# A change to a kernel

A Trainium2 kernel in Tile. Each change is traced through the code before it is run; then its result is given, and at the end why.

## The inputs

From the reference program:

~~~python
D_MODEL = 1024
BATCH = 1
SEQ = 256
DEPTH = 1
GRID_W = 64
CTX_LEN = 256
N_HEADS = 4
D_KEY = D_MODEL // 2
D_VAL = D_MODEL
HEAD_K = D_KEY // N_HEADS
HEAD_V = D_VAL // N_HEADS
DECAY_RANK = 16
DECAY_TAU = 16.0
CHUNK = 64
D_CONV = D_MODEL
CONV_W = 3
D_FF = ((-(-8 * D_MODEL // 3)) + 255) // 256 * 256
EPS = 1e-6
IN_SPLITS = (D_KEY, D_KEY, D_VAL, D_VAL, 2 * DECAY_RANK, D_CONV, D_CONV, D_CONV, D_MODEL, D_MODEL)
N_IN = sum(IN_SPLITS)
Q_BLOCK = 128
D_FF_2 = 2816
FFN_RES_WEIGHT = 0.5
ADA_SUBLAYERS = 3
ADA_WIDTH = ADA_SUBLAYERS * 3 * D_MODEL
MLA_HEADS = 8
MLA_Q_RANK = 256
MLA_KV_RANK = 128
MLA_NOPE = 64
MLA_ROPE = 32
MLA_V = 64
ROPE_THETA = 10000.0
CA_HEADS = 8
CA_HEAD_DIM = 64
CA_LEFT_CHUNKS = 8
CA_BAND = CA_LEFT_CHUNKS + 1
MAX_REL_DIST = 256
CA_WIDTH = CA_HEADS * CA_HEAD_DIM
MLA_OUT_WIDTH = MLA_HEADS * MLA_V
W_IN_COLS = MLA_Q_RANK + MLA_KV_RANK + MLA_ROPE + 3 * CA_WIDTH + 2 * D_MODEL
NEG_INF = -1e30
_drawn_inputs = setup_inputs
def setup_inputs(seed=0):
    out = dict(first_inputs(seed))
    for name, value in second_inputs(seed + 1).items():
        if name != "x":
            out[name + "_2"] = value
    return out
def setup_inputs(seed=0):
    import zlib
    import numpy as np
    out = dict(_drawn_inputs(seed))
    spreads = {}
    factors = {'ctx': 2.909,
     'c_ctx': 4.092,
     'b_ada': 4.261,
     'g_mix': 6.292,
     'w_dec_up': 3.168,
     'b_dec': 38.377,
     'g_head': 64.0,
     'g_ffn': 29.118,
     'g_final': 2.794,
     'mla_q_norm_2': 8.0,
     'mla_kv_norm_2': 3.252,
     'rel_bias_2': 4.617,
     'ffn2_norm_2': 3.999}
    for name, (base, spread) in spreads.items():
        noise = np.random.default_rng([zlib.crc32(name.encode()), seed]).standard_normal(out[name].shape)
        drawn = base * np.exp(spread * noise) if base else spread * noise
        out[name] = __import__('jax').numpy.asarray(drawn.astype(out[name].dtype))
    for name, factor in factors.items():
        out[name] = (out[name] * factor).astype(out[name].dtype)
    return out
~~~

## The kernel

This version passes the check below. Parts that the changes do not touch are left out, as marked.

~~~python
from contextlib import ExitStack
import numpy as np
import concourse.bass as bass
import concourse.tile as tile
from concourse import mybir
from concourse.masks import make_identity
from concourse._compat import with_exitstack
F32 = mybir.dt.float32
F32R = mybir.dt.float32r
BF16 = mybir.dt.bfloat16
I32 = mybir.dt.int32
U8 = mybir.dt.uint8
# ... lines 13 to 15 left out
PSUM = bass.MemoryType.PSUM
P = 128
D = 1024
KT = 8
T = 256
NB = 2
F = 2816
FT = F // P
EPS = 1e-6
NPAGES = 14
RECENT = 16
SPARE = 8
HALVES = (slice(0, 512), slice(512, D))
# ... lines 29 to 39 stand in the diff
R_C, R_CC, R_C2, R_GMIX, R_BADA, R_GFFN, R_END = 0, 8, 16, 24, 32, 48, 56
R_ADA, R_WCONV, R_BDEC, R_QN, R_KVN, R_N1, R_MIXN, R_N2, R_END2 = 0, 64, 88, 96, 98, 99, 107, 115, 123
def flat(ap):
    return ap.rearrange("p a b -> p (a b)")
class Buf:
    def __init__(self, ap, page, off, size):
        self.ap, self.page, self.off, self.size = ap, page, off, size
class Page:
    def __init__(self, tile_, kind):
        self.tile, self.kind = tile_, kind
        self.free = [(8, 0, -1000)]
    def take(self, size, piece):
        z, off, stamp = piece
        self.free.remove(piece)
        while z > size:
            z //= 2
            self.free.append((z, off + z, stamp))
        return off
    def give(self, off, size, stamp):
# ... lines 59 to 66 left out
        self.free.append((size, off, stamp))
class Arena:
    def __init__(self, pool, n):
        self.pool, self.n, self.open, self.clock, self.spare = pool, n, [], 0, 0
    def get(self, *dims, dt=F32):
        n = 1
        for d in dims:
            n *= d
        size = 1
        while size * 256 < n:
            size *= 2
        self.clock += 1
        found = [(self.clock - p[2] < RECENT, p[0], p[2], i) for i, pg in enumerate(self.open)
                 if pg.kind == dt for p in pg.free if p[0] >= size]
        best = min(found, default=None)
        if best is None or (best[0] and len(self.open) < self.n - self.spare):
            assert len(self.open) < self.n, "arena is full"
            pg = Page(self.pool.tile([P, 2048], dt, tag="page", name="page"), dt)
            self.open.append(pg)
            piece = pg.free[0]
        else:
            pg = self.open[best[3]]
            piece = next(p for p in pg.free if p[0] == best[1] and p[2] == best[2])
        off = pg.take(size, piece)
        ap = pg.tile[:, off * 256:off * 256 + n]
        if len(dims) == 2:
            ap = ap.rearrange("p (a b) -> p a b", a=dims[0])
        elif len(dims) == 3:
            ap = ap.rearrange("p (a b c) -> p a b c", a=dims[0], b=dims[1])
        return Buf(ap, pg, off, size)
    def put(self, *bufs):
        for b in bufs:
            b.page.give(b.off, b.size, self.clock)
            if b.page.free[0][0] == 8:
                self.open.remove(b.page)
# ... lines 102 to 108 stand in the diff
    wrp = ctx.enter_context(tc.tile_pool(name="wrp", bufs=3))
    whp = ctx.enter_context(tc.tile_pool(name="whp", bufs=4))
    wlp = ctx.enter_context(tc.tile_pool(name="wlp", bufs=4))
    pgp = ctx.enter_context(tc.tile_pool(name="pgp", bufs=NPAGES))
    smp = ctx.enter_context(tc.tile_pool(name="smp", bufs=24))
    pa = ctx.enter_context(tc.tile_pool(name="pa", bufs=5, space=PSUM))
    pt = ctx.enter_context(tc.tile_pool(name="pt", bufs=3, space=PSUM))
    ar = Arena(pgp, NPAGES)
    def acc_bank():
        return pa.tile([P, 512], F32, tag="a", name="a")
    def tmp_bank():
        return pt.tile([P, 512], F32, tag="t", name="t")
    def small(n):
# ... lines 122 to 138 stand in the diff
            x_in[m, t] = ar.get(D)
            SP.dma_start(x_in[m, t].ap, I[("x", "ctx")[m]][t * P:(t + 1) * P, :])
    raws = {}
    def load_raws(q):
        for which in (1, 0):
            c0 = (1 - which) * D + q * 256
            raws[which, q] = b = ar.get(KT, 256)
            SP.dma_start(b.ap, I["w_ada"][:, c0:c0 + 256].rearrange("(k p) c -> p k c", p=P))
    wdec = ar.get(2, 512)
# ... lines 148 to 159 stand in the diff
    ps = tmp_bank()
    TE.transpose(ps[:, :R_END], rows1[:R_END, :], ident[:R_END, :R_END])
    V.tensor_copy(v1, ps[:, :R_END])
    def vcol2(r, n=1):
        return v2[:, r:r + n]
    cs1 = const.tile([P, KT, 32], F32, tag="cs1", name="cs1")
    V.memset(cs1, 0.0)
    S.activation(cs1[:, :, 0:1], v1[:, R_C:R_C + 8].unsqueeze(2), AF.Silu)
    S.activation(cs1[:, :, 1:2], v1[:, R_CC:R_CC + 8].unsqueeze(2), AF.Silu)
    cs2 = const.tile([P, KT], F32, tag="cs2", name="cs2")
    S.activation(cs2, v1[:, R_C2:R_C2 + 8], AF.Silu)
    def vcol(r, n=1):
        return v1[:, r:r + n]
    def rstd_of(ss, n, inv):
        ms = small(n)
        V.tensor_scalar(ms, ss, inv, EPS, op0=ALU.mult, op1=ALU.add)
        r = small(n)
        G.tensor_tensor(r, ms, mhalf[:, :n], op=ALU.pow)
        return r
    def normed(src):
        xn = ar.get(D)
        ss = small(1)
        S.activation(xn.ap, src, AF.Square, accum_out=ss)
        r = rstd_of(ss, 1, 1.0 / D)
        V.tensor_scalar(xn.ap[:, :512], src[:, :512], r, None, op0=ALU.mult)
        S.activation(xn.ap[:, 512:], src[:, 512:], AF.Copy, scale=r)
        return xn
    class Act:
        def __init__(self, nk):
            self.h, self.l = ar.get(nk, T, dt=F32R), ar.get(nk, T, dt=F32R)
# ... lines 190 to 192 left out
        def hs(self, k, sl):
            return self.H[:, k, sl]
        def ls(self, k, sl):
            return self.L[:, k, sl]
    TS = [slice(0, P), slice(P, 2 * P)]
    ALLT = slice(0, T)
    def norm_mod_T(src, t, AB, act):
        xn = normed(src)
        for g in range(2):
            ps = tmp_bank().rearrange("p (a b) -> p a b", a=4)
            hf = ar.get(4, P)
            for j in range(4):
                k = 4 * g + j
                TE.transpose(ps[:, j, :], xn.ap[:, k * P:(k + 1) * P], ident)
            if HF == 2:
                for j in range(4):
                    k = 4 * g + j
                    S.activation(hf.ap[:, j, :], ps[:, j, :], AF.Identity,
                                 bias=AB[:, 1, k:k + 1], scale=AB[:, 0, k:k + 1])
                S.copy(act.H[:, 4 * g:4 * g + 4, TS[t]], hf.ap)
            elif HF == 3:
                for jj in (0, 2):
                    for j in (jj, jj + 1):
                        k = 4 * g + j
                        S.activation(hf.ap[:, j, :], ps[:, j, :], AF.Identity,
                                     bias=AB[:, 1, k:k + 1], scale=AB[:, 0, k:k + 1])
                    S.copy(act.H[:, 4 * g + jj:4 * g + jj + 2, TS[t]], hf.ap[:, jj:jj + 2])
# ... lines 220 to 241 left out
    class Slab:
# ... lines 243 to 247 left out
        def split(self):
            raw, nk = self.raw, self.nk
            n = raw.shape[1]
            hi = whp.tile([P, 2048], F32R, tag="hi", name="hi")[:, :n]
            S.copy(hi, raw)
            lo = wlp.tile([P, 2048], F32R, tag="lo", name="lo")[:, :n]
            V.tensor_sub(lo, raw, f_(hi))
            self.H = hi.rearrange("p (k c) -> p k c", k=nk)
            self.L = lo.rearrange("p (k c) -> p k c", k=nk)
# ... lines 257 to 308 left out
        TE.matmul(ps, lhsT=xh, rhs=wh, start=start, stop=False)
        TE.matmul(ps, lhsT=xh, rhs=wl, start=False, stop=False)
        TE.matmul(ps, lhsT=xl, rhs=wh, start=False, stop=stop)
# ... lines 312 to 314 left out
        TE.matmul(ps, lhsT=wh, rhs=xh, start=start, stop=False)
        TE.matmul(ps, lhsT=wh, rhs=xl, start=False, stop=False)
        TE.matmul(ps, lhsT=wl, rhs=xh, start=False, stop=stop)
    def proj_cols(act, w, c0, m):
        slab = take(w, 0, KT, c0, m * P)
        ps = acc_bank().rearrange("p (a b) -> p a b", a=2)
        for i in range(m):
            for k in range(KT):
                mm_col(ps[:, i, :], act, k, slab, k, slice(i * P, (i + 1) * P),
                       start=(i == 0 and k == 0), stop=(i == m - 1 and k == KT - 1))
        return ps
    def proj_tok_slab(pss, act, w, r0, c0, n):
        s = take(w, r0, 4, c0, n)
        for kk in range(4):
            for t in range(NB):
                k = s.k0 + kk
                mm_tok(pss[t][:, :n], act, k, t, s, kk, slice(0, n), k == 0, k == KT - 1)
    def proj_tok(act, w, c0, n):
        pss = [acc_bank() for _ in range(NB)]
# ... lines 334 to 336 left out
    def dense_out(act_of, nk, w, hold, done, name, last=False):
# ... lines 338 to 346 left out
        for t in range(NB):
            for c in range(2):
                pss[t][c] = acc_bank()
        for i in range(ns):
# ... lines 351 to 354 left out
            else:
                go(s, 0)
                slabs.append(s)
# ... lines 358 to 368 left out
    def ada_acc(w, c0, cs):
        acc = ar.get(512)
        for half in range(2):
            rb = ar.get(4, 512)
            raw = rb.ap
            r0 = half * 512
            SP.dma_start(raw, w[r0:r0 + 512, c0:c0 + 512].rearrange("(k p) c -> p k c", p=P))
            for kk in range(4):
                k = half * 4 + kk
                if k == 0:
                    V.tensor_scalar(acc.ap, raw[:, kk, :], cs[:, k:k + 1], None, op0=ALU.mult)
                else:
                    V.scalar_tensor_tensor(acc.ap, raw[:, kk, :], cs[:, k:k + 1], acc.ap,
# ... lines 382 to 387 stand in the diff
        acc = ada_acc(w, c0 + half * 512, cs)
        brow = ar.get(512)
        r = (c0 + half * 512) // P
# ... lines 391 to 423 stand in the diff
        for half in range(2):
            jobs[name].append(lambda half=half: ada_vec(w, c_sh, cs, half, AB, 1, b_sh, None))
            jobs[name].append(lambda half=half: ada_vec(w, c_sc, cs, half, AB, 0, b_sc, gcol))
    gate = {}
    def gate_jobs(name, w, b, c0, cs, scale):
# ... lines 429 to 432 left out
        jobs[name] = [lambda half=half: ada_gate(w, b, c0, cs, half, gate_of, scale)
                      for half in range(2)]
# ... lines 435 to 439 left out
    def made_all(*names):
        assert not pending and not any(jobs[n] for n in names)
    def at(point, age=2):
        clock[0] += age
        flush(AGE)
        for _ in range(POINTS.count(point)):
            if queue:
                pending.append((clock[0], jobs[queue.pop(0)].pop(0)()))
    AB_f0, AB_f1, AB_m2, AB_f2 = (ab_tile(i) for i in range(4))
    wa, wa2, b1, b2 = I["w_ada"], I["w_ada_2"], I["b_ada"], I["b_ada_2"]
    vec_jobs("f0", wa, 3 * D, 4 * D, cs1v, AB_f0, vcol2(R_ADA, 8), vcol2(R_ADA + 8, 8),
             vcol(R_GFFN, 8))
    vec_jobs("f1", wa2, 0, D, cs2, AB_f1, vcol2(R_ADA + 16, 8), vcol2(R_ADA + 24, 8), vcol2(R_N1, 8))
    vec_jobs("m2", wa2, 3 * D, 4 * D, cs2, AB_m2, vcol2(R_ADA + 32, 8), vcol2(R_ADA + 40, 8),
             vcol2(R_MIXN, 8))
    vec_jobs("f2", wa2, 6 * D, 7 * D, cs2, AB_f2, vcol2(R_ADA + 48, 8), vcol2(R_ADA + 56, 8),
             vcol2(R_N2, 8))
    gate_jobs("gt1", wa, b1, 2 * D, cs1v, 1.0)
    gate_jobs("gt2", wa, b1, 5 * D, cs1v, 1.0)
    gate_jobs("g1", wa2, b2, 2 * D, cs2, 0.5)
    gate_jobs("g2", wa2, b2, 5 * D, cs2, 1.0)
    gate_jobs("g3", wa2, b2, 8 * D, cs2, 0.5)
    AB1 = [const.tile([P, 2, KT], F32, tag=f"abs{m}", name=f"abs{m}") for m in range(2)]
    xT = [ar.get(KT, T), ar.get(KT, T)]
    def start_norm(m):
        for t in range(NB):
            x, junk = x_in[m, t].ap, flat(xT[m].ap)[:, t * D:(t + 1) * D]
            ss = small(1)
            S.activation(junk, x, AF.Square, accum_out=ss)
            r = rstd_of(ss, 1, 1.0 / D)
            V.tensor_scalar(x, x, r, None, op0=ALU.mult)
    def start_transpose(m):
        for t in range(NB):
            for g in range(2):
                ps = tmp_bank().rearrange("p (a b) -> p a b", a=4)
                for j in range(4):
                    k = 4 * g + j
                    TE.transpose(ps[:, j, :], x_in[m, t].ap[:, k * P:(k + 1) * P], ident)
                (V.tensor_copy if g else S.copy)(xT[m].ap[:, 4 * g:4 * g + 4, TS[t]], ps)
            ar.put(x_in[m, t])
    def start_gemv(q):
        ps = acc_bank()
        for i, which in enumerate((1, 0)):
            rb = raws[which, q]
            for s in range(2):
                for g in range(4):
                    TE.matmul(ps[32 * g:32 * g + 32, i * 256:i * 256 + 256],
                              lhsT=cs1[:, 4 * s + g, :], rhs=rb.ap[:, 4 * s + g, :],
                              start=(s == 0), stop=(s == 1), tile_position=(0, 32 * g))
            ar.put(rb)
        S.copy(ev.ap, ps)
    def start_ab(q):
        hs = slice(q * 2, q * 2 + 2)
        pv = tmp_bank()[:, 0:8].rearrange("p (a b) -> p a b", a=4)
        for j in range(4):
            TE.matmul(pv[:, j, :], lhsT=ev.ap[:, j * P:(j + 1) * P], rhs=sel,
                      start=True, stop=True)
        for m in range(2):
            V.tensor_add(AB1[m][:, 1, hs], pv[:, 0:2, m], vcol(R_BADA + 2 * q, 2))
            tmp = small(2)
            V.tensor_add(tmp, pv[:, 2:4, m], vcol(R_BADA + 8 + 2 * q, 2))
            V.scalar_tensor_tensor(AB1[m][:, 0, hs], tmp, 1.0, vcol(R_GMIX + 2 * q, 2),
                                   op0=ALU.add, op1=ALU.mult)
    def start_modulate(q, ms=(0, 1)):
        for m in ms:
            for k in (2 * q, 2 * q + 1):
                S.activation(hT[m].H[:, k, :], xT[m].ap[:, k, :], AF.Identity,
                             bias=AB1[m][:, 1, k:k + 1], scale=AB1[m][:, 0, k:k + 1])
                V.tensor_scalar(xT[m].ap[:, k, :], xT[m].ap[:, k, :], AB1[m][:, 0, k:k + 1],
# ... lines 509 to 524 stand in the diff
                r0 = 32 * g + 16 * d
                SP.dma_start(wdec.ap[r0:r0 + 16, d, :], I["w_dec_up"][d])
    with tc.manual_schedule(engines={ENG.PE, ENG.Activation, ENG.DVE}):
        slabs = []
        def load_k(q):
            if q:
                load_raws(q)
            slabs.append(Slab("w_in", q * 256, 2, C_K, 512))
# ... lines 533 to 536 left out
        psk = [acc_bank().rearrange("p (a b) -> p a b", a=2) for _ in range(4)]
        def k_tile(k, ms=(0, 1)):
            w = slabs[k // 2]
            for m in ms:
                for i, (wp, xp) in enumerate(((w.H, hT[m].H), (w.H, hT[m].L), (w.L, hT[m].H))):
                    for h in range(4):
                        TE.matmul(psk[h][:, m, :], lhsT=wp[:, k % 2, h * P:(h + 1) * P],
# ... lines 544 to 547 left out
        slabs[0].split()
        start_gemv(0)
        start_ab(0)
        hT = [Act(KT), Act(KT)]
# ... lines 552 to 561 left out
        slabs[1].split()
# ... lines 563 to 566 left out
        slabs[2].split()
# ... lines 568 to 573 left out
        slabs[3].split()
# ... lines 575 to 578 left out
        wdd = ar.get(KT, 32)
        late_loads()
        k_tile(5, (1,))
        k_tile(6)
        k_tile(7)
    kT = [ar.get(4, T), ar.get(4, T)]
    for h in range(4):
        S.copy(kT[1].ap[:, h, :], psk[h][:, 1, :])
        V.tensor_copy(kT[0].ap[:, h, :], psk[h][:, 0, :])
# ... lines 588 to 601 stand in the diff
    ar.put(rows1b, rows2b, ev)
    ddT = ar.get(2, T)
    V.tensor_copy(ddT.ap, psd)
    ar.put(wdd)
    ar.put(*xT)
    ar.spare = SPARE
    msk = const.tile([P, 2, NB, P], U8, tag="msk", name="msk")
    mf = ar.get(2, P)
    G.memset(mf.ap, 1.0)
    G.affine_select(out=mf.ap[:, 0, :], in_=mf.ap[:, 0, :], compare_op=ALU.is_ge, fill=0.0,
                    base=0, pattern=[[1, P]], channel_multiplier=-1)
    G.affine_select(out=mf.ap[:, 1, :], in_=mf.ap[:, 1, :], compare_op=ALU.is_ge, fill=0.0,
                    base=0, pattern=[[-1, P]], channel_multiplier=1)
    G.memset(mf.ap[0:64, :, 64:128], 0.0)
    G.memset(mf.ap[64:128, :, 0:64], 0.0)
    for d in range(2):
        G.tensor_copy(msk[:, d], mf.ap[:, d:d + 1, :].to_broadcast([P, NB, P]))
    ar.put(mf)
    rst = []
    for d in range(2):
        b = ar.get(4, 64)
        G.memset(b.ap, 1.0)
        G.memset(b.ap[:, :, 63 * d:63 * d + 1], 0.0)
# ... lines 625 to 632 stand in the diff
    laT, kdc, S0, head = {}, {}, {}, {}
    def hcols(h):
        return slice(h * T, (h + 1) * T)
    def gla_decay(hs):
        tms = {}
        with tc.manual_schedule(engines={mybir.EngineType.Activation}):
            gla_decay_(hs, tms)
    def gla_decay_(hs, tms):
        for h in hs:
            for d in range(2):
                psz = tmp_bank()
                TE.matmul(psz, lhsT=wdec.ap[:, d, h * P:(h + 1) * P], rhs=flat(ddT.ap),
                          start=True, stop=True)
                bd = vcol2(R_BDEC + d * 4 + h)
                tm, mn = ar.get(512), ar.get(512)
                S.activation(tm.ap, psz, AF.Abs, bias=bd)
                V.tensor_scalar(mn.ap, psz, bd, 0.0, op0=ALU.add, op1=ALU.min)
                S.activation(tm.ap, tm.ap, AF.Exp, scale=-1.0)
                tms[d, h] = tm, mn
        for tm, _ in tms.values():
            S.activation(tm.ap, tm.ap, AF.Ln, bias=1.0)
        for (d, h), (tm, mn) in tms.items():
            laT[d, h], E = ar.get(T), ar.get(T)
            V.tensor_sub(laT[d, h].ap, mn.ap[:, T:], tm.ap[:, T:])
            V.tensor_sub(tm.ap[:, :T], mn.ap[:, :T], tm.ap[:, :T])
# ... lines 658 to 668 stand in the diff
            kdc[d, h] = E
            ar.put(tm, mn)
    def gla_context(h):
        ps = tmp_bank().rearrange("p (a b) -> p a b", a=4)
        for d in range(2):
            for t in range(NB):
                TE.transpose(ps[:, 2 * d + t, :], kdc[d, h].ap[:, TS[t]], ident)
        kc = ar.get(4, P)
        S.copy(kc.ap, ps)
        ps = tmp_bank().rearrange("p (a b) -> p a b", a=2)
        for d in range(2):
            ar.put(kdc[d, h])
            for t in range(NB):
                TE.matmul(ps[:, d, :], lhsT=kc.ap[:, 2 * d + t, :], rhs=vt[1].ap[:, t, hcols(h)],
                          start=(d == 0 and t == 0), stop=(d == 1 and t == 1))
        for d in range(2):
            S0[d, h] = ar.get(T)
            S.copy(S0[d, h].ap, ps[:, d, :])
        ar.put(kc)
    def gla_factors(h):
        g = head[h] = {}
        for d in range(2):
            e4, e1, e2, kd = (ar.get(4, 64) for _ in range(4))
            b3 = e4.ap
            rev = (lambda a: a) if d == 0 else (lambda a: a[:, ::-1])
            V.tensor_tensor_scan(rev(flat(b3)), rev(flat(rst[d].ap)), rev(laT[d, h].ap), 0.0,
                                 op0=ALU.mult, op1=ALU.add)
# ... lines 696 to 698 left out
            V.tensor_tensor(e2.ap, b3, b3[:, :, mid:mid + 1].to_broadcast([P, 4, 64]),
                            op=ALU.subtract)
            V.tensor_tensor(kd.ap, b3[:, :, last:last + 1].to_broadcast([P, 4, 64]), b3,
# ... lines 702 to 705 left out
            dec = small(4)
# ... lines 707 to 709 left out
            for e, z in ((e1, q2), (e2, k2), (kd, k2), (e4, q2)):
                V.tensor_mul(flat(e.ap), flat(e.ap), z)
            g[d] = e1, e2, kd, e4, dec
    def gla_scores(h):
        g = head[h]
        psT = tmp_bank().rearrange("p (a b) -> p a b", a=4)
        for d in range(2):
            for t in range(NB):
                TE.transpose(psT[:, 2 * d + t, :], flat(g[d][2].ap)[:, TS[t]], ident)
        g["kds"] = kds = ar.get(4, P)
        S.copy(kds.ap, psT)
        psf = tmp_bank()
        TE.matmul(psf, lhsT=zero[:, :P], rhs=zero, start=True, stop=False)
        pss = psf.rearrange("p (d a b) -> p d a b", d=2, a=2)
        for d in range(2):
            e1, e2 = flat(g[d][0].ap), flat(g[d][1].ap)
            for t in range(NB):
                for c in range(4):
                    j0, c0 = 32 * c, 64 * (c // 2)
                    i0, i1 = (c0, c0 + 64) if c % 2 == d else (j0, j0 + 32)
                    TE.matmul(pss[j0:j0 + 32, d, t, i0:i1],
                              lhsT=e2[:, t * P + j0:t * P + j0 + 32],
                              rhs=e1[:, t * P + i0:t * P + i1],
                              start=False, stop=(d == 1 and t == 1), tile_position=(0, j0))
        g["sm"] = sm = ar.get(2, NB, P)
        G.memset(sm.ap, 0.0)
        V.copy_predicated(sm.ap, msk, pss)
        V.tensor_add(sm.ap[:, 0], sm.ap[:, 0], sm.ap[:, 1])
        for d in range(2):
# ... lines 739 to 760 stand in the diff
        for t in range(NB):
            po = tmp_bank()[:, 0:T]
            TE.matmul(po, lhsT=g["sm"].ap[:, 0, t, :], rhs=vt[0].ap[:, t, hcols(h)],
                      start=True, stop=False)
            for d in range(2):
                for i in range(2):
                    n = 2 * t + i
                    TE.matmul(po[64 * i:64 * i + 64, :], lhsT=g[d][3].ap[:, n, :],
                              rhs=g["St"][d][n].ap, start=False, stop=(d == 1))
            S.copy(o_all.ap[:, t, hcols(h)], po)
            junk = ar.get(T)
            S.activation(junk.ap, po, AF.Square, accum_out=oss[:, t * 4 + h:t * 4 + h + 1])
            ar.put(junk)
        ar.put(g["sm"], g[0][3], g[1][3], *g["St"][0].values(), *g["St"][1].values())
    for c in range(2):
        pss = [acc_bank() for _ in range(4)]
        for r in (0, 512):
            s = take("w_in", r, 4, C_V + c * 512, 512)
            at(f"v{2 * c + r // 512}")
            for kk in range(4):
                k = s.k0 + kk
                for i in range(4):
                    m, t = (1, i) if i < 2 else (0, i - 2)
                    mm_tok(pss[i], hT[m], k, t, s, kk, slice(0, 512), k == 0, k == KT - 1)
                if kk == 1 and c == 1:
                    gla_context(r // 512)
            if r == 0:
                gla_decay((2 * c, 2 * c + 1))
# ... lines 789 to 795 stand in the diff
    for j in range(2):
        ps = proj_cols(hx, "w_in", C_Q + j * 256, 2)
        gla_context(2 + j)
        S.activation(qT.ap[:, 2 * j:2 * j + 2, :], ps, AF.Copy, scale=float(P) ** -0.5)
    ar.put(kT[1], vt[1])
# ... lines 801 to 803 left out
    for i in range(2 * 4 + 3):
        for j, st in reversed(list(enumerate(stages))):
            if (i - j) % 2 == 0 and 0 <= (i - j) // 2 < 4:
                side.append(lambda st=st, h=(i - j) // 2: st(h))
# ... lines 808 to 812 left out
    for p in range(4):
        pcc = proj_cols(hx, "w_in", C_CC + p * 256, 2)
        cc, yb = ar.get(2, T), ar.get(2, T)
        S.copy(cc.ap, pcc)
# ... lines 817 to 819 left out
        for i in range(2):
# ... lines 821 to 823 left out
            S.activation(y, u, AF.Copy, scale=vcol2(R_WCONV + 8 + kt))
            V.scalar_tensor_tensor(y[:, :, 1:], u[:, :, :63], vcol2(R_WCONV + kt), y[:, :, 1:],
                                   op0=ALU.mult, op1=ALU.add)
            V.scalar_tensor_tensor(y[:, :, :63], u[:, :, 1:], vcol2(R_WCONV + 16 + kt),
                                   y[:, :, :63], op0=ALU.mult, op1=ALU.add)
        step()
        pcb = proj_cols(hx, "w_in", C_CB + p * 256, 2)
        kk = slice(2 * p, 2 * p + 2)
        V.tensor_mul(yb.ap, yb.ap, pcb)
        S.copy(uc.H[:, kk, :], yb.ap)
        V.tensor_sub(uc.L[:, kk, :], yb.ap, f_(uc.H[:, kk, :]))
# ... lines 835 to 838 left out
    for c in range(2):
        cs = slice(c * 512, c * 512 + 512)
        pss = [acc_bank() for _ in range(NB)]
# ... lines 842 to 849 left out
    ar.put(qT, kT[0], vt[0], *rst)
    def conv_done(t, pss):
        for c in range(2):
            cs = slice(c * 512, c * 512 + 512)
# ... lines 854 to 856 left out
    ghb = ar.get(T)
    SP.dma_start(ghb.ap, I["g_head"].to_broadcast([P, T]))
    sg = ar.get(NB, D)
    for c in range(2):
        pss = proj_tok(hx, "w_in", C_G + c * 512, 512)
        for t in range(NB):
# ... lines 863 to 865 left out
            V.tensor_mul(v, v, ghb.ap.unsqueeze(1).to_broadcast([P, 2, T]))
        at(f"g{c}")
    orst = rstd_of(oss, 8, 1.0 / T)
    for t in range(NB):
        for h in range(4):
            hc = slice(h * T, (h + 1) * T)
            V.scalar_tensor_tensor(sg.ap[:, t, hc], o_all.ap[:, t, hc],
                                   orst[:, t * 4 + h:t * 4 + h + 1], sg.ap[:, t, hc],
                                   op0=ALU.mult, op1=ALU.mult)
# ... lines 875 to 887 left out
    def gla_done(t, pss):
        for c in range(2):
            cs = slice(c * 512, c * 512 + 512)
# ... lines 891 to 897 left out
    def residual(t, pss, gate):
        tmp = ar.get(D)
        for c in range(2):
            cs = slice(c * 512, c * 512 + 512)
            V.tensor_mul(tmp.ap[:, cs], pss[c], gate.ap[:, cs])
            V.tensor_add(xr[t][:, cs], xr[t][:, cs], tmp.ap[:, cs])
        ar.put(tmp)
    state = {}
    xb = [ar.get(D) for _ in range(NB)]
    xr = [b.ap for b in xb]
    for t in range(NB):
        SP.dma_start(xr[t], I["x"][t * P:(t + 1) * P, :])
    def mix_done(t, pss):
        made_all("f0", "gt1")
        residual(t, pss, gate["gt1"])
        if t == 0:
            state["h"] = Act(KT)
        norm_mod_T(xr[t], t, AB_f0, state["h"])
# ... lines 916 to 921 stand in the diff
            def __init__(self, hb, lb):
                self.H, self.L = hb.ap, lb.ap
            def hs(self, k, sl):
                return self.H[:, k, sl]
            def ls(self, k, sl):
                return self.L[:, k, sl]
        ms = [M(a, b) for a, b in m]
        sa, sb = [None, None], [None, None]
        for t in range(NB):
            psa, psb = acc_bank(), acc_bank()
            for half in range(2):
                for ps, ss, c in ((psa, sa, 0), (psb, sb, F)):
                    if t == 0:
                        ss[half] = take(w1, half * 512, 4, c, 512)
                    s = ss[half]
                    for kk in range(4):
                        k = half * 4 + kk
                        mm_tok(ps, h, k, t, s, kk, slice(0, 512), k == 0, k == KT - 1)
            st = ar.get(512)
            S.activation(st.ap, psa, AF.Silu)
            V.tensor_mul(st.ap, st.ap, psb)
            ps = tmp_bank().rearrange("p (a b) -> p a b", a=4)
            for j in range(4):
                TE.transpose(ps[:, j, :], st.ap[:, j * P:(j + 1) * P], ident)
            for j in range(2):
                S.copy(ms[j].H[:, :, TS[t]], ps[:, 2 * j:2 * j + 2, :])
                V.tensor_sub(ms[j].L[:, :, TS[t]], ps[:, 2 * j:2 * j + 2, :], f_(ms[j].H[:, :, TS[t]]))
            ar.put(st)
        for p in range(2, FT // 2):
            psa = proj_cols(h, w1, p * 256, 2)
            sb_ = ar.get(2, T)
# ... lines 953 to 956 left out
            S.copy(ms[p].H, sl)
            V.tensor_sub(ms[p].L, sl, f_(ms[p].H))
# ... lines 959 to 965 left out
    SP.dma_start(gfb.ap, I["g_final"].to_broadcast([P, D]))
    def ffn0_done(t, pss):
# ... lines 968 to 970 left out
        ss = small(1)
        S.activation(junk.ap, xr[t], AF.Square, accum_out=ss)
        ar.put(junk)
        r = rstd_of(ss, 1, 1.0 / D)
        V.scalar_tensor_tensor(xr[t], xr[t], r, gfb.ap, op0=ALU.mult, op1=ALU.mult)
        if t == 0:
            state["h"] = Act(KT)
# ... lines 978 to 983 stand in the diff
        if t == 0:
            state["h"] = Act(KT)
# ... lines 986 to 991 stand in the diff
    invf = const.tile([P, 16], F32, tag="invf", name="invf")
    SP.dma_start(invf, I["inv_freq"].to_broadcast([P, 16]))
    posf = small(NB)
    V.tensor_copy(posf, posi)
    rot = const.tile([P, 3, NB, 16], F32, tag="rot", name="rot")
    ang, sin_, cos_ = rot[:, 0], rot[:, 1], rot[:, 2]
    for b in range(NB):
        V.tensor_scalar(ang[:, b, :], invf, posf[:, b:b + 1], None, op0=ALU.mult)
    MAGIC = 12582912.0
    TP1, TP2 = 6.28125, 1.934051513671875e-03
    TP3 = float(np.float32(2.0 * np.pi - TP1 - TP2))
    V.tensor_scalar(sin_, ang, float(np.float32(0.5 / np.pi)), MAGIC, op0=ALU.mult, op1=ALU.add)
    V.tensor_scalar(sin_, sin_, -MAGIC, None, op0=ALU.add)
    for tp in (TP1, TP2, TP3):
        V.scalar_tensor_tensor(ang, sin_, -tp, ang, op0=ALU.mult, op1=ALU.add)
    V.tensor_scalar(ang, ang, 3.1415925, -3.1415925, op0=ALU.min, op1=ALU.max)
    S.activation(sin_, ang, AF.Sin)
    S.activation(cos_, ang, AF.Sin, scale=0.5)
    V.tensor_mul(cos_, cos_, cos_)
    V.tensor_scalar(cos_, cos_, -2.0, 1.0, op0=ALU.mult, op1=ALU.add)
    cav = ar.get(NB, 512)
    cqT = Act(3)
    lat = [ar.get(416) for _ in range(NB)]
    kpe = const.tile([P, NB, 32], F32, tag="kpe", name="kpe")
    sl_l, sl_v = [None, None], [None, None]
    def rope(dst, src, t, nh, shape):
        c = cos_[:, t:t + 1, :].to_broadcast([P, nh, 16])
        s = sin_[:, t:t + 1, :].to_broadcast([P, nh, 16])
        tm = ar.get(4, nh, 16)
        x1, x2 = src[:, :, 0:16], src[:, :, 16:32]
# ... lines 1022 to 1028 left out
    for t in range(NB):
        psl, psv = acc_bank(), acc_bank()
        for half in range(2):
            for ps, ss, c, n in ((psl, sl_l, C2_LAT, 416), (psv, sl_v, C2_CV, 512)):
                if t == 0:
                    ss[half] = take("w_in_2", half * 512, 4, c, n)
                s = ss[half]
                for kk in range(4):
                    k = half * 4 + kk
                    mm_tok(ps[:, :n], h2, k, t, s, kk, slice(0, n), k == 0, k == KT - 1)
        lt = lat[t].ap
        ss = small(2)
# ... lines 1041 to 1045 left out
        V.tensor_scalar(lt[:, 0:256], psl[:, 0:256], r[:, 0:1], None, op0=ALU.mult)
        V.tensor_scalar(lt[:, 256:384], psl[:, 256:384], r[:, 1:2], None, op0=ALU.mult)
        V.tensor_copy(lt[:, 384:416], psl[:, 384:416])
        S.copy(cav.ap[:, t, :], psv)
        rope(kpe[:, t:t + 1, :], lt[:, 384:416].unsqueeze(1), t, 1, None)
        ps = tmp_bank().rearrange("p (a b) -> p a b", a=4)
# ... lines 1052 to 1085 left out
        for src, dst in ((qc, qmT), (kc, kmT)):
# ... lines 1087 to 1105 left out
    banks = {}
    def att_scores(a):
# ... lines 1108 to 1111 left out
        else:
            r0, j = 64 * (h % 2), h // 2
            q, k, bias = caq.ap[r0:r0 + 64, j, :], cak.ap[r0:r0 + 64, j, :], rel_bias_tile(h)
            scale = 64.0 ** -0.5
        ps = tmp_bank()
# ... lines 1117 to 1137 left out
        ps = tmp_bank()
# ... lines 1139 to 1143 left out
    def att_values(a):
        latent, h = a["branch"], a["h"]
        v = (vm if latent else cav).ap[:, :, h * 64:h * 64 + 64]
        j, r0 = h // 2, 64 * (h % 2)
# ... lines 1148 to 1162 left out
    for g, c0 in ((1, C2_GB), (0, C2_GA)):
        for c in range(2):
            hold = {}
            def gate_half(i, g=g, c0=c0, c=c, hold=hold):
                if i == 0:
                    hold["ps"] = [acc_bank() for _ in range(NB)]
# ... lines 1169 to 1171 left out
                for kk in (2 * (i % 2), 2 * (i % 2) + 1):
                    for t in range(NB):
                        mm_tok(hold["ps"][t], h2, s.k0 + kk, t, s, kk, slice(0, 512),
                               s.k0 + kk == 0, s.k0 + kk == KT - 1)
                if i == 3:
                    for t in range(NB):
                        S.copy(sig[g].ap[:, t, c * 512:c * 512 + 512], hold["ps"][t])
            fill.extend(lambda i=i, f=gate_half: f(i) for i in range(4))
    seq = [dict(branch=False, h=h) for h in range(8)] + [dict(branch=True, h=h) for h in range(8)]
# ... lines 1181 to 1196 left out
    def branch(w, act, done):
        slabs = [take(w, 0, 4, c * 512, 512) for c in range(2)]
        for t in range(NB):
            for c in range(2):
                ps = acc_bank()
                for k in range(4):
                    mm_tok(ps, act, k, t, slabs[c], k, slice(0, 512), k == 0, k == 3)
# ... lines 1204 to 1207 left out
    def a_done(t, c, ps):
        cs = slice(c * 512, c * 512 + 512)
# ... lines 1210 to 1219 left out
    def mix2_done(t, pss):
        made_all("f2", "g2")
        residual(t, pss, gate["g2"])
        if t == 0:
            state["h"] = Act(KT)
        norm_mod_T(xr[t], t, AB_f2, state["h"])
# ... lines 1226 to 1231 stand in the diff
        made_all("g3")
        y, junk = ar.get(D), ar.get(D)
        ss, ms, r = small(2), small(2), small(1)
        for i, cs in enumerate(HALVES):
            x = xr[t][:, cs]
            V.tensor_mul(y.ap[:, cs], pss[i], gate["g3"].ap[:, cs])
            V.tensor_add(x, x, y.ap[:, cs])
            S.activation(junk.ap[:, cs], x, AF.Square, accum_out=ss[:, i:i + 1])
            if i == 0:
                V.tensor_scalar(ms[:, 0:1], ss[:, 0:1], 1.0 / D, EPS, op0=ALU.mult, op1=ALU.add)
            else:
                V.scalar_tensor_tensor(ms[:, 1:2], ss[:, 1:2], 1.0 / D, ms[:, 0:1],
                                       op0=ALU.mult, op1=ALU.add)
            V.tensor_mul(y.ap[:, cs], x, fnb.ap[:, cs])
        G.tensor_tensor(r, ms[:, 1:2], mhalf[:, 0:1], op=ALU.pow)
        V.tensor_scalar(y.ap[:, HALVES[0]], y.ap[:, HALVES[0]], r, None, op0=ALU.mult)
        S.activation(y.ap[:, HALVES[1]], y.ap[:, HALVES[1]], AF.Copy, scale=r)
        for eng, cs in zip((SP, S), HALVES):
            eng.dma_start(out[t * P:(t + 1) * P, cs], y.ap[:, cs])
    ffn(state["h"], "ffn2_w_in_2", "ffn2_w_out_2", ffn2_done, "f2")
_LAYOUT = {
    "x": (256, 1024), "c": (8, 128), "ctx": (256, 1024), "c_ctx": (8, 128),
    "w_ada": (1024, 6144), "b_ada": (48, 128), "g_mix": (8, 128), "w_in": (1024, 8224),
    "w_dec_up": (2, 16, 512), "b_dec": (8, 128), "g_head": (1, 256), "w_gla_out": (1024, 1024),
    "w_conv": (24, 128), "w_conv_out": (1024, 1024), "w_mix_out": (1024, 1024),
    "g_ffn": (8, 128), "w_ffn_in": (1024, 5632), "w_ffn_out": (2816, 1024), "g_final": (1, 1024),
    "c_2": (8, 128), "positions_2": (1, 256), "w_ada_2": (1024, 9216), "b_ada_2": (72, 128),
    "ffn1_norm_2": (8, 128), "ffn1_w_in_2": (1024, 5632), "ffn1_w_out_2": (2816, 1024),
    "mix_norm_2": (8, 128), "w_in_2": (1024, 4000), "mla_q_norm_2": (2, 128),
    "mla_w_uq_2": (256, 768), "mla_kv_norm_2": (1, 128), "mla_w_ukv_2": (128, 1024),
    "rel_bias_2": (8, 513), "w_branch_a_2": (512, 1024), "w_branch_b_2": (512, 1024),
    "w_out_2": (1024, 1024), "ffn2_norm_2": (8, 128), "ffn2_w_in_2": (1024, 5632),
    "ffn2_w_out_2": (2816, 1024), "final_norm_2": (1, 1024),
}
def _arrays(inputs):
    res = {}
    for name, shape in _LAYOUT.items():
        a = np.asarray(inputs[name])
# ... lines 1270 to 1275 stand in the diff
def kernel(**inputs):
    import concourse.bacc as _bacc
    from concourse.bass_utils import run_bass_kernel_spmd as _run
    nc = _bacc.Bacc("TRN2", target_bir_lowering=False, num_devices=1)
    arrays = {f"in_{k}_dram": a for k, a in _arrays(inputs).items()}
    aps = {}
    for k, a in arrays.items():
        aps[k[3:-5]] = nc.dram_tensor(k, a.shape, mybir.dt.from_np(a.dtype),
                                      kind="ExternalInput").ap()
    out = nc.dram_tensor("out_0_dram", (256, 1024), F32, kind="ExternalOutput").ap()
    with tile.TileContext(nc) as tc:
        kernel_body(tc, aps, out)
    r = _run(nc, [arrays], core_ids=[0])
    return r.results[0]["out_0_dram"].reshape(1, 256, 1024)
~~~

## The check

Each version is built for the chip and then run in the instruction-level simulator with its race detector on. The run must end, and the outputs must be finite and agree with the reference within bounds. A version can fail by a data race, a semaphore race, a deadlock, NaN or inf, wrong values, a read of memory that it has not written, or a refusal by the build. The simulator fills memory that was never written with NaN and refuses most reads of bytes that still belong to an earlier tile. Tile gives a tile its slot at its first write; tiles of one tag take their slots in the order in which the code first writes them, while other ready work may be reordered; a deadlock over slots is found when the kernel is built. The race detector takes semaphore waits and drains, with what follows from them, as order. Queue order serves between TensorE's matmuls and transposes, except in the row-tile case below; on another engine it does not order a compute instruction's write after an earlier compute instruction's read, whatever the distance. It also counts as data races, when nothing orders them, two engines on one PSUM bank and 32-partition quadrant, reads included; two matmuls from different row tiles of one tiling mode into one bank and quadrant; and two Pool instructions in which different Q7 cores both read or both write the same 16 partitions, the cores being counted from each operand's start partition. A wait on an engine's compute instruction covers its earlier compute instructions. Most reads of SBUF or PSUM bytes last written under another tensor's name are refused, padding included.

## Change 1, to the kernel above

~~~diff
--- before.py
+++ after.py
@@ -29,11 +29,12 @@
 LOOK = 2
 AGE = 5
 HF = 3
+STATES = ((0, 0, 0, 0), (1, 3, 1, 0), (0, 2, 0, 1), (0, 1, 1, 1), (1, 2, 2, 0), (1, 1, 2, 1))
 NEG = -1e30
 QUEUE = ("f0", "f0", "f0", "f0", "f1", "f1", "gt1", "gt1", "gt2", "gt2", "f1", "f1", "g1", "g1",
          "m2", "m2", "m2", "m2", "g2", "g2", "f2", "f2", "f2", "f2", "g3", "g3")
-POINTS = ("v0 v1 v2 v3 cv2 cv3 gb0 gb1 co1 g0 g1 f0i2 f0i4 f0i6 f0i8 f0i10 f0o1 f0o4 "
-          "f1i2 f1i4 f1i6 f1i8 f1i10 f1o2 f2i3 f2i5").split()
+POINTS = ("v0 v1 v2 v3 cv2 cv3 gb0 gb1 co1 g0 g1 f0i2 f0i4 f0i6 f0i8 f0i10 f0o1 f0o4 f1i2 "
+          "f1i4 f1i6 f1i8 f1i10 f1o2 f2i3 f2i5").split()
 C_Q, C_K, C_V, C_G, C_DD, C_CB, C_CC, C_CH, C_GA, C_GB = (
     0, 512, 1024, 2048, 3072, 3104, 4128, 5152, 6176, 7200)
 C2_LAT, C2_CQ, C2_CK, C2_CV, C2_GA, C2_GB = 0, 416, 928, 1440, 1952, 2976
@@ -102,7 +103,7 @@
 def f_(ap):
     return ap.bitcast(F32)
 @with_exitstack
-def kernel_body(ctx: ExitStack, tc: tile.TileContext, I: dict, out: bass.AP):
+def kernel_body(ctx: ExitStack, tc: tile.TileContext, I: dict, out: bass.AP, dump=None):
     nc = tc.nc
     V, S, G, TE, SP = nc.vector, nc.scalar, nc.gpsimd, nc.tensor, nc.sync
     const = ctx.enter_context(tc.tile_pool(name="const", bufs=1))
@@ -122,17 +123,16 @@
         return smp.tile([P, 16], F32, tag="s", name="s")[:, :n]
     ident = const.tile([P, P], F32, tag="ident", name="ident")
     make_identity(nc, ident)
-    ones = const.tile([P, P], F32, tag="ones", name="ones")
-    V.memset(ones, 1.0)
+    onesr = const.tile([P, P], F32R, tag="onesr", name="onesr")
+    V.memset(f_(onesr), 1.0)
     mhalf = const.tile([P, 16], F32, tag="mhalf", name="mhalf")
     V.memset(mhalf, -0.5)
     sel = const.tile([P, 2], F32, tag="sel", name="sel")
     V.tensor_reduce(sel, ident.rearrange("p (g m) -> p m g", g=4)[:, 0:2, :],
                     axis=mybir.AxisListType.X, op=ALU.add)
-    def rows(tile_, r0, src, eng=S):
-        eng.dma_start(tile_[r0:r0 + src.shape[0], :], src)
     rows1b, rows2b = ar.get(P), ar.get(P)
     rows1, rows2 = rows1b.ap, rows2b.ap
+    S.dma_start(rows1[:R_END, :], I["rows1"])
     x_in = {}
     def load_tokens(m):
         for t in range(NB):
@@ -148,12 +148,6 @@
     ev = ar.get(512)
     G.memset(wdec.ap, 0.0)
     load_tokens(0)
-    rows(rows1, R_C, I["c"])
-    rows(rows1, R_CC, I["c_ctx"])
-    rows(rows1, R_C2, I["c_2"])
-    rows(rows1, R_GMIX, I["g_mix"])
-    rows(rows1, R_BADA, I["b_ada"][0:16, :])
-    rows(rows1, R_GFFN, I["g_ffn"])
     load_raws(0)
     v1 = const.tile([P, R_END], F32, tag="v1", name="v1")
     v2 = const.tile([P, R_END2], F32, tag="v2", name="v2")
@@ -382,6 +376,12 @@
                                            op0=ALU.mult, op1=ALU.add)
             ar.put(rb)
         return acc
+    def in_two(acc):
+        hi, lo = ar.get(512, dt=F32R), ar.get(512, dt=F32R)
+        S.copy(hi.ap, acc.ap)
+        V.tensor_sub(lo.ap, acc.ap, f_(hi.ap))
+        ar.put(acc)
+        return hi, lo
     cs1v = const.tile([P, KT], F32, tag="cs1v", name="cs1v")
     S.activation(cs1v, v1[:, R_C:R_C + 8], AF.Silu)
     def ada_gate(w, b, c0, cs, half, gate_of, scale):
@@ -391,33 +391,34 @@
         SP.dma_start(brow.ap[0:1, :], b[r:r + 4, :].rearrange("(o r) c -> o (r c)", o=1))
         V.tensor_add(acc.ap[0:1, :], acc.ap[0:1, :], brow.ap[0:1, :])
         ar.put(brow)
+        parts = in_two(acc)
         dst = gate_of()
         def rest():
             ps = tmp_bank()
-            TE.matmul(ps, lhsT=ones, rhs=acc.ap, start=True, stop=True)
+            for i, part in enumerate(parts):
+                TE.matmul(ps, lhsT=onesr, rhs=part.ap, start=(i == 0), stop=(i == 1))
             S.activation(dst.ap[:, half * 512:half * 512 + 512], ps, AF.Copy, scale=scale)
-            ar.put(acc)
+            ar.put(*parts)
         return rest
     def ada_vec(w, c0, cs, half, AB, which, bcol, gcol):
         acc = ada_acc(w, c0 + half * 512, cs)
         def rest():
-            ps = tmp_bank()
+            ps = tmp_bank().rearrange("p (a b) -> p a b", a=4)
             for j in range(4):
-                TE.matmul(ps[:, j:j + 1], lhsT=acc.ap[:, j * P:(j + 1) * P], rhs=ones[:, 0:1],
-                          start=True, stop=True)
+                TE.transpose(ps[:, j, :], acc.ap[:, j * P:(j + 1) * P], ident)
             hs = slice(half * 4, half * 4 + 4)
+            tmp = small(4)
+            V.tensor_reduce(tmp, ps, axis=mybir.AxisListType.X, op=ALU.add)
             if which == 1:
-                V.tensor_add(AB[:, 1, hs], ps[:, 0:4], bcol[:, hs])
+                V.tensor_add(AB[:, 1, hs], tmp, bcol[:, hs])
             else:
-                tmp = small(4)
-                V.tensor_add(tmp, ps[:, 0:4], bcol[:, hs])
+                V.tensor_add(tmp, tmp, bcol[:, hs])
                 V.scalar_tensor_tensor(AB[:, 0, hs], tmp, 1.0, gcol[:, hs],
                                        op0=ALU.add, op1=ALU.mult)
             ar.put(acc)
         return rest
     def ab_tile(i):
         return const.tile([P, 2, KT], F32, tag=f"ab{i}", name=f"ab{i}")
-    jobs = []
     jobs = {}
     def vec_jobs(name, w, c_sh, c_sc, cs, AB, b_sh, b_sc, gcol):
         jobs[name] = []
@@ -509,16 +510,7 @@
                                 AB1[m][:, 1, k:k + 1], op0=ALU.mult, op1=ALU.add)
                 V.tensor_sub(hT[m].L[:, k, :], xT[m].ap[:, k, :], f_(hT[m].H[:, k, :]))
     def late_loads():
-        rows(rows2, R_ADA, I["b_ada"][24:40, :], SP)
-        for i in range(3):
-            rows(rows2, R_ADA + 16 + 16 * i, I["b_ada_2"][24 * i:24 * i + 16, :], SP)
-        rows(rows2, R_WCONV, I["w_conv"], SP)
-        rows(rows2, R_BDEC, I["b_dec"], SP)
-        rows(rows2, R_QN, I["mla_q_norm_2"], SP)
-        rows(rows2, R_KVN, I["mla_kv_norm_2"], SP)
-        rows(rows2, R_N1, I["ffn1_norm_2"], SP)
-        rows(rows2, R_MIXN, I["mix_norm_2"], SP)
-        rows(rows2, R_N2, I["ffn2_norm_2"], SP)
+        SP.dma_start(rows2[:R_END2, :], I["rows2"])
         SP.dma_start(wdd.ap, I["w_in"][:, C_DD:C_DD + 32].rearrange("(k p) c -> p k c", p=P))
         for g in range(4):
             for d in range(2):
@@ -588,14 +580,11 @@
     psd = acc_bank().rearrange("p (a b) -> p a b", a=2)
     for s in range(2):
         for mi, m in enumerate((1, 0)):
-            for part in range(2):
-                for g in range(4):
-                    k = 4 * s + g
-                    src = (hT[m].hs if part == 0 else hT[m].ls)(k, ALLT)
-                    TE.matmul(psd[32 * g:32 * g + 32, mi, :], lhsT=wdd.ap[:, k, :], rhs=f_(src),
-                              start=(s == 0 and mi == 0 and part == 0),
-                              stop=(s == 1 and mi == 1 and part == 1),
-                              tile_position=(0, 32 * g))
+            for g in range(4):
+                k = 4 * s + g
+                TE.matmul(psd[32 * g:32 * g + 32, mi, :], lhsT=wdd.ap[:, k, :],
+                          rhs=xT[m].ap[:, k, :], start=(s == 0 and mi == 0),
+                          stop=(s == 1 and mi == 1), tile_position=(0, 32 * g))
     ps = tmp_bank()
     TE.transpose(ps[:, :R_END2], rows2[:R_END2, :], ident[:R_END2, :R_END2])
     V.tensor_copy(v2, ps[:, :R_END2])
@@ -625,8 +614,8 @@
         rst.append(b)
     zero = const.tile([P, 512], BF16, tag="zero", name="zero")
     G.memset(zero, 0.0)
-    onesr = ar.get(T)
-    G.memset(onesr.ap, 1.0)
+    ones_t = ar.get(T)
+    G.memset(ones_t.ap, 1.0)
     vt = [ar.get(NB, D), ar.get(NB, D)]
     oss = const.tile([P, 8], F32, tag="oss", name="oss")
     ITAU = 1.0 / 16.0
@@ -658,11 +647,11 @@
             lc = tm.ap
             if d == 0:
                 V.memset(E.ap[:, T - 1:T], 0.0)
-                V.tensor_tensor_scan(E.ap[:, T - 2::-1], onesr.ap[:, 1:], lc[:, T - 1:0:-1],
+                V.tensor_tensor_scan(E.ap[:, T - 2::-1], ones_t.ap[:, 1:], lc[:, T - 1:0:-1],
                                      0.0, op0=ALU.mult, op1=ALU.add)
             else:
                 V.memset(E.ap[:, 0:1], 0.0)
-                V.tensor_tensor_scan(E.ap[:, 1:], onesr.ap[:, 1:], lc[:, :T - 1],
+                V.tensor_tensor_scan(E.ap[:, 1:], ones_t.ap[:, 1:], lc[:, :T - 1],
                                      0.0, op0=ALU.mult, op1=ALU.add)
             S.activation(E.ap, E.ap, AF.Exp, scale=ITAU)
             V.tensor_mul(E.ap, E.ap, kT[1].ap[:, h, :])
@@ -739,22 +728,21 @@
             ar.put(*g[d][:3])
     def gla_states(h):
         g = head[h]
-        g["St"] = {}
-        for d in range(2):
-            order = (0, 1, 2, 3) if d == 0 else (3, 2, 1, 0)
-            st = {order[0]: S0[d, h]}
-            bank = None
-            for i in range(3):
-                n = order[i]
-                o = 64 * (n % 2)
-                if i % 2 == 0:
-                    bank = tmp_bank().rearrange("p (a b) -> p a b", a=2)
-                TE.matmul(bank[:, i % 2, :], lhsT=g["kds"].ap[o:o + 64, 2 * d + n // 2, :],
-                          rhs=vt[0].ap[o:o + 64, n // 2, hcols(h)], start=True, stop=True)
-                st[order[i + 1]] = ar.get(T)
-                V.scalar_tensor_tensor(st[order[i + 1]].ap, st[n].ap, g[d][4][:, n:n + 1],
-                                       bank[:, i % 2, :], op0=ALU.mult, op1=ALU.add)
-            g["St"][d] = st
+        order = ((0, 1, 2, 3), (3, 2, 1, 0))
+        banks = [tmp_bank().rearrange("p (a b) -> p a b", a=2) for _ in range(3)]
+        grow = {}
+        for i, (d, n, bank, half) in enumerate(STATES):
+            o = 64 * (n % 2)
+            grow[d, n] = banks[bank][:, half, :]
+            TE.matmul(grow[d, n], lhsT=g["kds"].ap[o:o + 64, 2 * d + n // 2, :],
+                      rhs=vt[0].ap[o:o + 64, n // 2, hcols(h)], start=True, stop=True)
+        g["St"] = {d: {order[d][0]: S0[d, h]} for d in range(2)}
+        for i in range(3):
+            for d in range(2):
+                st, n = g["St"][d], order[d][i]
+                b = st[order[d][i + 1]] = ar.get(T)
+                V.scalar_tensor_tensor(b.ap, st[n].ap, g[d][4][:, n:n + 1], grow[d, n],
+                                       op0=ALU.mult, op1=ALU.add)
         ar.put(g["kds"])
     def gla_outputs(h):
         g = head[h]
@@ -789,7 +777,7 @@
         for i in range(4):
             m, t = (1, i) if i < 2 else (0, i - 2)
             (S.copy if i % 2 else V.tensor_copy)(vt[m].ap[:, t, c * 512:c * 512 + 512], pss[i])
-    ar.put(wdec, ddT, onesr)
+    ar.put(wdec, ddT, ones_t)
     hT[1].drop()
     hx = hT[0]
     qT = ar.get(4, T)
@@ -916,6 +904,8 @@
     dense_out(lambda k: (mg, k), KT, "w_mix_out", 4, mix_done, "mo")
     mg.drop()
     ar.put(gate["gt1"])
+    if dump:
+        dump("x_mix1", xr)
     def ffn(h, w1, w2, done, name):
         m = [[ar.get(2, T, dt=F32R), ar.get(2, T, dt=F32R)] for _ in range(FT // 2)]
         class M:
@@ -978,6 +968,8 @@
         norm_mod_T(xr[t], t, AB_f1, state["h"])
     ffn(state["h"], "w_ffn_in", "w_ffn_out", ffn0_done, "f0")
     ar.put(gate["gt2"], gfb)
+    if dump:
+        dump("x_b1", xr)
     def ffn1_done(t, pss):
         made_all("m2", "g1")
         residual(t, pss, gate["g1"])
@@ -986,6 +978,8 @@
         norm_mod_T(xr[t], t, AB_m2, state["h"])
     ffn(state["h"], "ffn1_w_in_2", "ffn1_w_out_2", ffn1_done, "f1")
     ar.put(gate["g1"])
+    if dump:
+        dump("x_f1", xr)
     h2 = state["h"]
     posi = const.tile([P, NB], I32, tag="posi", name="posi")
     SP.dma_start(posi, I["positions_2"].rearrange("o (b p) -> p (o b)", p=P))
@@ -1226,6 +1220,8 @@
     dense_out(lambda k: (mg2, k), KT, "w_out_2", 4, mix2_done, "m2o")
     mg2.drop()
     ar.put(gate["g2"])
+    if dump:
+        dump("x_mix2", xr)
     fnb = ar.get(D)
     SP.dma_start(fnb.ap, I["final_norm_2"].to_broadcast([P, D]))
     def ffn2_done(t, pss):
@@ -1270,6 +1266,12 @@
         if name == "rel_bias_2":
             a = a[0].T
         res[name] = np.ascontiguousarray(a.reshape(shape))
+    b, b2 = res["b_ada"], res["b_ada_2"]
+    res["rows1"] = np.concatenate([res["c"], res["c_ctx"], res["c_2"], res["g_mix"], b[0:16],
+                                   res["g_ffn"]])
+    res["rows2"] = np.concatenate([b[24:40], b2[0:16], b2[24:40], b2[48:64], res["w_conv"],
+                                   res["b_dec"], res["mla_q_norm_2"], res["mla_kv_norm_2"],
+                                   res["ffn1_norm_2"], res["mix_norm_2"], res["ffn2_norm_2"]])
     res["inv_freq"] = (np.float32(10000.0) ** (-np.arange(0, 32, 2, dtype=np.float32)
                                                / np.float32(32))).reshape(1, 16)
     return res
~~~

### Trace

1. The diff, in its order.
   - `STATES`: six (d, n, bank, half) tuples. `POINTS` is re-wrapped only. `dump=None` is added.
   - `ones` (F32) becomes `onesr` (F32R, [128, 128], const).
   - The `rows` helper and its row DMAs are replaced by two DMAs from `I["rows1"]` and `I["rows2"]`, built in `_arrays`.
   - `in_two`: two F32R arena buffers of [128, 512].
   - `ada_gate`: two F32R matmuls into one bank. `ada_vec`: four transposes and a reduce. `jobs = []` is dropped.
   - `psd`: one F32 pass over `xT` in place of two over `hT`.
   - The arena `onesr` becomes `ones_t`.
   - `gla_states`: three banks of tag "t" at once, six matmuls first, then six vector ops.
   - Four `dump` calls, guarded.

2. `POINTS`: the old first line ends "f0o4 " and continues with f1i2; the new one has the same words in the same order. `if dump:` with None emits nothing. `jobs = []` was overwritten on the next line. All three close.

3. Row packing. `rows1` holds 8 + 8 + 8 + 8 + 16 + 8 = 56 rows, which is `R_END`, and the starts 0, 8, 16, 24, 32, 48 match the constants. `rows2` holds 16 + 3×16 = 64, then 24 to 88, 8 to 96, 2 to 98, 1 to 99, and 8, 8, 8 to 107, 115, 123, which is `R_END2`. The order wconv, bdec, qn, kvn, n1, mixn, n2 matches. The keys become `in_rows1_dram`, and `k[3:-5]` gives back `rows1`. The transposes read `rows1[:R_END]` and `rows2[:R_END2]`, exactly the rows written. `rows1` gets its DMA on the scalar queue before the transpose in the code, and Tile adds the wait. Closed.

4. Is `onesr` written under its own name before use? `V.memset(f_(onesr), 1.0)` writes all 128×128 words of that tile through a bitcast. The value 1.0 needs no rounding. The arena tensor that carried the Python name is now `ones_t` at its memset, both scans and the `ar.put`, so the closure in `ada_gate` keeps the const tile. Whether a left-out line still names `ones` or `rows` cannot be seen.

5. `ada_gate`: does hi + lo keep the sum? `S.copy(hi.ap, acc.ap)` rounds to F32R, `V.tensor_sub` takes the remainder, and `acc` is put only after both reads. The matmuls run `start=(i == 0)`, `stop=(i == 1)` in one bank over 512 columns, 2 KiB. By the Trainium skill's page on PSUM the first clears the bits and the second adds. Both have K = 128, so no row tile arises. The bias row was added on partition 0 before the split. Values hold. Each part takes 2 of a page's 8 units, on an F32R page; the arena's occupancy cannot be formed from the printed lines.

6. `ada_vec`: `ps[:, j, :]` is the transpose of 128 columns of `acc`, so element (c, j, p) is acc[p, 128j + c]. Reducing over X gives `tmp[c, j]`, the sum over partitions that the matmul with ones gave. The bank is 4 × 128 × 4 B = 2 KiB. `tensor_reduce` has one PSUM input, and `tmp` is an SBUF small of four columns. The transposes are K = 128. Holds.

7. `psd`: does `xT` still hold raw values? `start_modulate` writes `V.tensor_scalar(xT[m].ap[:, k, :], xT[m].ap[:, k, :], AB1..., op0=ALU.mult, op1=ALU.add)` in place, then L = xT − H. So `xT` equals H + L in F32, and `ar.put(*xT)` stands after the loop. First trip s = 0, mi = 0, g = 0: start True, quadrant 0, columns 0–255. At mi = 1 the start is False on cleared bits of columns 256–511, so it overwrites; s = 1 adds. The four g are column tiles in separate quadrants. Holds.

8. `gla_states`, slots. `tmp_bank()` is called three times for a pool of `bufs=3`. First writes come at i = 0 (bank 0), i = 1 (bank 1) and i = 4 (bank 2), the same order as the calls. Each waits only for releases of tiles used by earlier code, and no later tile of the tag is needed to finish the six vector reads. No cycle.

9. `gla_states`, values. The tuples cover d = 0 with n = 0, 1, 2 and d = 1 with n = 3, 2, 1, as `order[d][:3]` needs. Two `start=True` matmuls in one bank write disjoint halves and neither accumulates; bits are cleared, data stays. The update chain runs per direction as before. Values hold if writes are ordered.

10. `gla_states`, row tiles. `o = 64 * (n % 2)` sets the start partition of `lhsT` and `rhs`, with K = 64, so o = 0 and o = 64 are two row tiles; the output is [128, 256], all four quadrants.
    - bank 0: (0, 0) has o = 0; (0, 2) has o = 0. Same row tile.
    - bank 1: (1, 3) has o = 64; (0, 1) has o = 64. Same row tile.
    - bank 2: (1, 2) has o = 0; (1, 1) has o = 64. Different row tiles, one bank, all quadrants.

11. Does anything order the two writes of bank 2? In the removed block, the pairs n = 0 then 1 also crossed row tiles in one bank, but `V.scalar_tensor_tensor` read `bank[:, i % 2, :]` between them, so the second matmul had to wait for a vector read of its bank, which itself waited for the first matmul. In the new block all six matmuls precede every vector read. The matmul for (1, 1) depends on `kds`, `vt[0]` and the slot of bank 2; the first matmul there also needs these. None is a wait on the matmul for (1, 2). What remains is queue order on TensorE.

12. Is queue order enough? The Trainium skill's PSUM page says that different row tiles may not access one PSUM bank at the same time and that software must synchronise them; it reports that two such TensorE writes to one bank and quadrant raise the collision error. The check counts it as a data race. Tile keys TensorE pairs by queue order only, so it adds no semaphore here. It recurs for each of four heads.

13. Weighing. The packing, `psd`, `ada_vec` and `ada_gate` changes hold by the printed lines; arena occupancy is open but nothing shows an overflow. The pair (1, 2) and (1, 1) in bank 2 has no vector read between its row tiles, whatever the schedule. The forecast is a data race in PSUM reported in `gla_states`.

Verdict before the run: it fails with a data race (chance of passing: 7 in 100).

### Result

The version failed with a data race.

~~~text
PsumBankConflict: PSUM bank conflict (core 0): PE WRITE(t_1417) and the earlier PE WRITE(t_1417) both use PSUM bank 7, partitions 0-31, and nothing orders them: the earlier instruction is PE instruction #777 and engine PE is only synchronized with PE instructions through #724. PSUM collision: two Tensor Engine matmuls from different row tiles (stationary operands at SBUF partitions 0 and 64, tiling mode 64x128) write the same PSUM bank quadrant (partitions 0-127 and 0-127) without ordering. The PE array runs different row tiles of one tiling mode concurrently; on trn2 this is NRT error 1004 (PSUM_COLLISION) at 4 or more fp32 columns per matmul and silently wrong sums at 1-2 columns.
Prior Instruction I-1422 :  PE Matmult out=[dt.float32@t_1417_set:[[512, 128], [1, 256]]] in=[dt.float32@page_679_set+1024:[[2048, 64], [1, 256]], dt.float32@page_634_set+384:[[2048, 64], [1, 128]]] start_tensor_calc=True stop_tensor_calc=True tile_size=(64, 128) tile_position=(0, 0) 
Current Instruction I-1423 :  PE Matmult out=[dt.float32@t_1417_set+256:[[512, 128], [1, 256]]] in=[dt.float32@page_679_set+131072:[[2048, 64], [1, 256]], dt.float32@page_634_set+131328:[[2048, 64], [1, 128]]] start_tensor_calc=True stop_tensor_calc=True tile_size=(64, 128) tile_position=(64, 0)  update:S[PE_49]+=2
~~~

## Trying a fix

Steps 10 and 11 found it: I-1422 (tile_position (0, 0)) and I-1423 ((64, 0)) write the halves of t_1417, bank 7, for (1, 2) and (1, 1). With three products per row tile, no pairing over three banks avoids a mixed bank; a read must separate its writes.

~~~diff
--- before.py
+++ after.py
@@ -732,11 +732,15 @@
         banks = [tmp_bank().rearrange("p (a b) -> p a b", a=2) for _ in range(3)]
         grow = {}
-        for i, (d, n, bank, half) in enumerate(STATES):
+        def product(d, n, bank, half):
             o = 64 * (n % 2)
             grow[d, n] = banks[bank][:, half, :]
             TE.matmul(grow[d, n], lhsT=g["kds"].ap[o:o + 64, 2 * d + n // 2, :],
                       rhs=vt[0].ap[o:o + 64, n // 2, hcols(h)], start=True, stop=True)
+        for state in STATES[:5]:
+            product(*state)
         g["St"] = {d: {order[d][0]: S0[d, h]} for d in range(2)}
         for i in range(3):
+            if i == 2:
+                product(*STATES[5])
             for d in range(2):
                 st, n = g["St"][d], order[d][i]
~~~

The product for (1, 1) now follows the vector read of `grow[1, 2]` at i = 1, so it waits for that read, which waited for the first matmul. Five products still precede the updates, and `grow[1, 1]` is set before its use at i = 2. First writes of the three banks keep their order, and the reads needed before the sixth product use only written banks, so no slot cycle arises. The risk left is a later fault hidden by this stop. Chance of passing: 88 in 100.

The patched version passed the check.

The patched version passed, which confirms that the vector read of `grow[1, 2]` orders the two writes of bank 2 on every head; it was not run on a chip. The patch cures the fault: five products still come ahead of the updates, and the sixth waits for the first four. "a read must separate its writes" is too strong: another wait would also serve, and so would a different bank for (1, 1), though the pools `pa` and `pt` already hold all eight PSUM banks between them. The change's other hunks were tested only together.

## Why change 1 failed

The rule is in the message and in the Trainium skill's PSUM page: different row tiles of one tiling mode must not write one bank and quadrant without ordering. The removed code also crossed row tiles in a bank, but `V.scalar_tensor_tensor` read the bank between the two matmuls, so the second had to follow that read. A chip would be expected to meet the fault too: the page measures error 1004 at 4 or more columns, and these have 256 (this kernel not run on one).

The trace in hindsight. The forecast was right. Step 10 decided it by listing o per bank, and steps 11 and 12 showed that no wait stood between the two matmuls. The build and run of the failing version settle step 4's doubt about names in left-out lines and step 5's about arena space. The patched version keeps the row packing, the `ada_gate` and `ada_vec` changes and the `xT` pass for `psd`, and its outputs agree with the reference within bounds, which bears out the values in steps 3, 5 to 7 and 9 together, though none of them alone. Step 7 rests partly on left-out lines for when each `start_modulate` runs.

To carry over. When matmuls are batched ahead of the vector reads that stood between them, list each one's stationary start partition per PSUM bank: two row tiles of one tiling mode in one bank and quadrant need a wait or an explicit drain, since TensorE queue order does not serve there.
